# A change to a kernel

A Trainium2 kernel in raw Bass. Each change is traced through the code before it is run; then its result is given, and at the end why.

## The inputs

From the reference program:

~~~python
D_MODEL = 1024
BATCH = 1
SEQ = 512
DEPTH = 1
CHUNK = 64
NORM_EPS = 1e-6
N_HEADS_A = 4
HEAD_DIM_A = 128
KEY_DIM_A = N_HEADS_A * HEAD_DIM_A
VAL_DIM_A = N_HEADS_A * HEAD_DIM_A
CONV_WIDTH = 4
CONV_DIM = 2 * KEY_DIM_A + VAL_DIM_A
N_Q_HEADS_B = 8
N_KV_HEADS_B = 2
GQA_GROUP = N_Q_HEADS_B // N_KV_HEADS_B
HEAD_DIM_B = 64
Q_DIM_B = N_Q_HEADS_B * HEAD_DIM_B
KV_DIM_B = N_KV_HEADS_B * HEAD_DIM_B
WINDOW = 128
WINDOW_CHUNKS = WINDOW // CHUNK
IN_PROJ_WIDTHS = (CONV_DIM, VAL_DIM_A, N_HEADS_A, N_HEADS_A, Q_DIM_B, KV_DIM_B, KV_DIM_B, D_MODEL, D_MODEL)
IN_PROJ_DIM = sum(IN_PROJ_WIDTHS)
N_EXPERT_GROUPS = 4
EXPERTS_PER_GROUP = 4
N_EXPERTS = N_EXPERT_GROUPS * EXPERTS_PER_GROUP
TOP_K_IN_GROUP = 2
D_FF_EXPERT = 256
kernel_name = "hybrid_deltanet_swa_hmoe_block"
_drawn_inputs = setup_inputs
def setup_inputs(seed: int = 0) -> dict:
    key = jax.random.key(seed)
    ks = jax.random.split(key, 20)
    f32 = jnp.float32
    L = DEPTH
    def dense(k, shape, fan_in):
        return jax.random.normal(k, shape, f32) * fan_in ** -0.5
    def gain(k, shape):
        return 1.0 + 0.02 * jax.random.normal(k, shape, f32)
    dt = jnp.exp(jax.random.uniform(ks[5], (L, N_HEADS_A), f32, jnp.log(1e-3), jnp.log(1e-1)))
    return {
        "x": jax.random.normal(ks[0], (BATCH, SEQ, D_MODEL), f32),
        "norm_mix_w": gain(ks[1], (L, D_MODEL)),
        "w_in": dense(ks[2], (L, D_MODEL, IN_PROJ_DIM), D_MODEL),
        "conv_w": dense(ks[3], (L, CONV_WIDTH, CONV_DIM), CONV_WIDTH),
        "a_log": jnp.log(jax.random.uniform(ks[4], (L, N_HEADS_A), f32, 1.0, 16.0)),
        "dt_bias": dt + jnp.log(-jnp.expm1(-dt)),
        "delta_norm_w": gain(ks[6], (L, HEAD_DIM_A)),
        "sinks": 0.5 * jax.random.normal(ks[7], (L, N_Q_HEADS_B), f32),
        "w_out_a": dense(ks[8], (L, VAL_DIM_A, D_MODEL), VAL_DIM_A),
        "w_out_b": dense(ks[9], (L, Q_DIM_B, D_MODEL), Q_DIM_B),
        "w_out": dense(ks[10], (L, D_MODEL, D_MODEL), D_MODEL),
        "norm_ffn_w": gain(ks[11], (L, D_MODEL)),
        "w_router_group": dense(ks[12], (L, D_MODEL, N_EXPERT_GROUPS), D_MODEL),
        "b_router_group": 0.01 * jax.random.normal(ks[13], (L, N_EXPERT_GROUPS), f32),
        "w_router_expert": dense(ks[14], (L, D_MODEL, N_EXPERTS), D_MODEL),
        "b_router_expert": 0.01 * jax.random.normal(ks[15], (L, N_EXPERTS), f32),
        "w_gate": dense(ks[16], (L, N_EXPERTS, D_MODEL, D_FF_EXPERT), D_MODEL),
        "w_up": dense(ks[17], (L, N_EXPERTS, D_MODEL, D_FF_EXPERT), D_MODEL),
        "w_down": dense(ks[18], (L, N_EXPERTS, D_FF_EXPERT, D_MODEL), D_FF_EXPERT),
        "norm_final_w": gain(ks[19], (D_MODEL,)),
    }
def setup_inputs(seed=0):
    import zlib
    import numpy as np
    out = dict(_drawn_inputs(seed))
    spreads = {}
    factors = {'norm_mix_w': 2.678,
     'delta_norm_w': 12.297,
     'sinks': 64.0,
     'b_router_group': 54.081,
     'b_router_expert': 38.696,
     'norm_final_w': 8.067,
     'norm_ffn_w': 8.0}
    for name, (base, spread) in spreads.items():
        noise = np.random.default_rng([zlib.crc32(name.encode()), seed]).standard_normal(out[name].shape)
        drawn = base * np.exp(spread * noise) if base else spread * noise
        out[name] = __import__('jax').numpy.asarray(drawn.astype(out[name].dtype))
    for name, factor in factors.items():
        out[name] = (out[name] * factor).astype(out[name].dtype)
    return out
~~~

## The kernel

This version passes the check below. Parts that the changes do not touch are left out, as marked.

~~~python
from contextlib import ExitStack
import numpy as np
import concourse.bass as bass
from concourse import mybir
F32 = mybir.dt.float32
F32R = mybir.dt.float32r
ALU = mybir.AluOpType
ACT = mybir.ActivationFunctionType
AX = mybir.AxisListType
P = 128
D = 1024
S = 512
KT = D // P
TT = S // P
CHUNK = 64
HA, DA = 4, 128
KEYS_A = HA * DA
CONV = 3 * KEYS_A
TAPS = 4
HB, DB = 8, 64
KVB = 2
GRP = HB // KVB
WIN = 3 * CHUNK
NG, EG = 4, 4
NE = NG * EG
FF = 256
EPS = 1e-6
NEG = -1.0e30
C_Z = CONV
C_BA = C_Z + KEYS_A
C_QB = C_BA + 2 * HA
C_KV = C_QB + HB * DB
C_GA = C_KV + 2 * KVB * DB
C_GB = C_GA + D
U = 2048
RING = 2
U_SIDE = 9
U_BRANCH = U_SIDE + 2 + 8
U_OUT = U_BRANCH + 4
UNITS_PRE = U_OUT + 4
ITEMS = 2 * U_SIDE
Z_ITEMS = KEYS_A // P
SIDE_ITEMS = 2 * (U_BRANCH - U_SIDE)
CONV_ITEMS = CONV // P
NORM_ITEMS = 2 * HA
KIND_G, KIND_U, KIND_D = 0, 1, 2
OVER = 2 * S // P - 1
UNITS = NE + OVER
EXPERT_RING = 8
UH = U // 2
BF16 = mybir.dt.bfloat16
I32 = mybir.dt.int32
EMPTY = 8192.0
def build(nc, a, out):
    ctx = ExitStack()
    cursor = [16512]
    def at(name, shape, dt, offset):
        return nc.alloc_sbuf_tensor_at(name, shape, dt, offset=offset)
    def region(nbytes):
        o = cursor[0]
        cursor[0] += (nbytes + 31) // 32 * 32
        return o
    def new(name, shape, dt=F32):
        return at(name, shape, dt, region(int(np.prod(shape[1:])) * 4))
    with ctx:
        def sem(name):
            return ctx.enter_context(nc.semaphore(name))
# ... lines 68 to 123 left out
        eraw = [at(f"ew_raw{i}", [P, UH], F32, (r_g if i < 6 else r_b) + 4096 * (i % 6)) for i in range(EXPERT_RING)]
# ... lines 125 to 146 left out
        def rt(name, shape, dt=F32):
            o = rt_at[0]
            rt_at[0] += (int(np.prod(shape[1:])) * 4 + 31) // 32 * 32
            return at(name, shape, dt, o)
# ... lines 151 to 163 left out
        over = rt("count_over", [P, NE, 3])
# ... lines 165 to 167 left out
        dpos = rt("extra_position_of_choice", [P, 2 * TT])
        zf = rt("extra_shifted", [P, OVER, 2 * TT])
        zq = rt("extra_rank", [P, OVER + 1, 2 * TT], BF16)
        past = rt("extra_past", [P, OVER, NE])
        pex = rt("extra_expert", [P, OVER])
        idf = rt("row_index_f", [P, 4, 2])
        assert rt_at[0] <= r_o + 4 * TT * D + 64, rt_at[0] - r_o
# ... lines 175 to 200 left out
        rw_raw = new("router_raw", [P, KT, NG + NE])
        prio = new("index_priority", [P, EG])
        before = new("earlier_tokens", [P, P])
        row_i = new("index_row_i", [P, P], I32)
        part_i = new("partition_i", [P, 1], I32)
        slot_n = new("extra_numbers", [P, OVER])
        slot_c = new("extra_offsets", [P, OVER])
        tile_n = new("unit_thresholds", [P, 3])
        upto = new("up_to_expert", [P, NE, NE])
        tokq = new("tile_code", [P, TT])
        idv = at("token_codes", [P, TT, NE, 4], BF16, region(TT * NE * 4 * 2))
        ovid = [at(f"extra_token_codes{k}", [P, TT, 4], BF16, region(TT * 4 * 2)) for k in range(2)]
        ue = new("extra_expert_i", [P, OVER], I32)
        ridx = new("row_index", [P, UNITS + 1, 2], I32)
        brg = new("router_bias", [P, NG + NE])
        row_rep = at("index_row_repeated", [P, P, 16], BF16, tri_at)
        assert cursor[0] <= 229368, cursor[0]
        ps = [ctx.enter_context(nc.psum_tensor(f"bank{i}", [P, S], F32)) for i in range(8)]
        x_in = [sem(f"x_in{t}") for t in range(TT)]
        small_in = sem("small_in")
        raw_in = [sem(f"raw_in{i}") for i in range(RING)]
        dve_step, act_step, pool_step = sem("dve_step"), sem("act_step"), sem("pool_step")
        consts = sem("consts_ready")
        eps_set = sem("eps_set")
        hi_done, lo_done = sem("w_hi_done"), sem("w_lo_done")
# ... lines 226 to 253 left out
        mg_ps, sg_done, mul_done = sem("merge_ps"), sem("gate_sigmoid"), sem("gate_product")
        mg_hi, mg_lo = sem("merged_hi_done"), sem("merged_lo_done")
        x2_in, out_used, y_done = sem("x_again"), sem("out_proj_ps"), sem("residual_done")
        ssq2, t_scaled, tt_ps, hf_act, hf_dve = sem("ssq2"), sem("ffn_scaled"), sem("ffn_F_ps"), sem("ffn_F_even"), sem("ffn_F_odd")
        lgf_ps, lgf_done, lg_ps = sem("router_F_ps"), sem("router_F_done"), sem("router_ps")
        gd_in, gd_out, ed_in, ed_out = (sem("group_arg"), sem("group_exp_done"), sem("pair_arg"), sem("pair_exp_done"))
        rows_out, route_consts = sem("ffn_rows_out"), sem("route_consts")
        sel_done, rank_ps, experts_known = sem("chosen_done"), sem("rank_ps"), sem("extra_experts_known")
        hot_done, ids_ps, ids_done = sem("rank_onehot_done"), sem("row_codes_ps"), sem("row_index_done")
        xg_in = [sem(f"unit_tokens_in{i}") for i in range(2)]
        ot_out = [sem(f"unit_rows_out{i}") for i in range(2)]
        eraw_in = [sem(f"ew_raw_in{i}") for i in range(EXPERT_RING)]
        ehi_done, elo_done = sem("ew_hi_done"), sem("ew_lo_done")
        xt_ps, xs_hi_done, xs_lo_done = sem("unit_in_ps"), sem("unit_in_hi_done"), sem("unit_in_lo_done")
        gu_ps, gsilu, hid_done, hidt_ps = sem("gate_up_ps"), sem("gate_silu_done"), sem("hidden_done"), sem("hidden_F_ps")
        hid_hi, hid_lo, dn_ps, ot_done = sem("hidden_hi_done"), sem("hidden_lo_done"), sem("down_ps"), sem("unit_out_done")
        pair_in = [sem(f"expert_rows_in{t}") for t in range(TT)]
        tok_added = sem("y_added")
        fin_done, stored = sem("final_done"), sem("stored")
        w_in = a["w_in"][0].rearrange("(k p) n -> p k n", p=P)
        def unit_sources(u):
            r = raw[u % RING][:, :].rearrange("p (k n) -> p k n", k=KT)
            if u < 6:
                return [(r, w_in[:, :, 256 * u:256 * (u + 1)])]
            if u < 8:
                q = w_in[:, :, C_QB:C_QB + HB * DB].rearrange("p k (g j c) -> p k j g c", g=KVB, j=GRP)
                return [(r[:, :, 128 * i + 64 * g:128 * i + 64 * g + 64], q[:, :, 2 * (u - 6) + i, g, :])
                        for i in range(2) for g in range(KVB)]
            if u < U_BRANCH:
                v = u - U_SIDE
                if v < 0:
                    o = C_KV
                elif v < 2:
                    o = C_Z + 256 * v
                else:
                    o = (C_GA, C_GB)[v % 2] + 256 * ((v - 2) // 2)
                return [(r, w_in[:, :, o:o + 256])]
            if u < U_OUT:
                cs = slice(256 * (u - U_BRANCH), 256 * (u - U_BRANCH + 1))
                return [(r[:, 0:4, :], a["w_out_a"][0].rearrange("(k p) n -> p k n", p=P)[:, :, cs]),
                        (r[:, 4:8, :], a["w_out_b"][0].rearrange("(k p) n -> p k n", p=P)[:, :, cs])]
            n_, kh = divmod(u - U_OUT, 2)
            return [(raw[u % RING][:, :].rearrange("p (k n) -> p k n", k=4),
                     a["w_out"][0].rearrange("(k p) n -> p k n", p=P)[:, 4 * kh:4 * kh + 4, 512 * n_:512 * (n_ + 1)])]
        def unit_dmas(u):
            return len(unit_sources(u))
        def raw_value(u):
            return 16 * sum(unit_dmas(v) for v in range(u % RING, u + 1, RING))
        def bc_mid(ap, n):
            return ap.unsqueeze(1).broadcast_to([ap.shape[0], n, ap.shape[1]])
        def bc_last(ap, n):
            return ap.unsqueeze(2).broadcast_to([ap.shape[0], ap.shape[1], n])
        def bank4(i):
            return ps[i][:, :].rearrange("p (h c) -> p h c", h=4)
        def side_bank(f):
            return ps[f % 2 + (6 if f < Z_ITEMS else 0)]
        def branch_bank(j, r):
            return ps[4 * ((j + 1) % 2) + r]
        def code_bank(b):
            return ps[5] if b % 2 else ps[7]
        def hid_bank(u):
            return ps[4][:, FF * (u % 2):FF * (u % 2) + FF].rearrange("p (f c) -> p f c", f=2)
        block = ctx.enter_context(nc.Block())
        def out_count(n_, kh, t=TT - 1):
            return (TT + 1) * n_ + (t + 2 if kh else 1)
        def wait_used(eng, v):
            if v < U_SIDE:
                eng.wait_ge(proj_ps, 2 * (v + 1))
            elif v < U_BRANCH:
                eng.wait_ge(side_ps, 2 * (v - U_SIDE + 1))
            elif v < U_OUT:
                eng.wait_ge(mg_ps, 4 * (v - U_BRANCH + 1))
            else:
                eng.wait_ge(out_used, out_count(*divmod(v - U_OUT, 2)))
        def place(kind, u, half=1):
            if kind == KIND_G:
                c = 3 * u - 2 if u > 1 else 2 * u
            elif kind == KIND_U:
                c = 3 * u if u > 1 else 2 * u + 1
            else:
                c = 3 * u + 5 if u < UNITS - 2 else 3 * UNITS - (UNITS - u)
            n = 2 * c + half
            return n % EXPERT_RING, n // EXPERT_RING + 1, n + 1
        def halves(gu, kind):
            return [gu[:, kind, KT // 2 * h:KT // 2 * (h + 1), :].rearrange("p k f -> p (k f)") for h in range(2)]
        h_rows = nc.dram_tensor("ffn_rows", (S, D), F32)
        o_rows = nc.dram_tensor("expert_rows_hbm", (2 * S, D), F32)
        w_gate_v = a["w_gate"][0].rearrange("e (p k) f -> e p (k f)", p=P)
        w_up_v = a["w_up"][0].rearrange("e (p k) f -> e p (k f)", p=P)
        w_down_v = a["w_down"][0].rearrange("e (f p) d -> e p f d", p=P)
        kv_ = lambda r: r[:, :].rearrange("p (k n) -> p k n", k=KT)
        def norms_at(i):
            behind = (6, 8, 10, 12, 13, 14, 15, 16)
            return [behind.index(i)] if i in behind else []
        @block.sync
        def _(sp):
            for t in range(TT):
                sp.dma_start(x[:, t, :], a["x"][0, t * P:(t + 1) * P, :]).then_inc(x_in[t], 16)
            sp.dma_start(rows[0:8, :], a["norm_mix_w"][0].rearrange("(k p) -> k p", p=P)).then_inc(small_in, 16)
            sp.dma_start(rows[8:56, :], a["conv_w"][0].rearrange("j (i p) -> (j i) p", p=P)).then_inc(small_in, 16)
            sp.dma_start(rows[56:57, :], a["delta_norm_w"]).then_inc(small_in, 16)
            sp.dma_start(ba_raw[:, :, :], w_in[:, :, C_BA:C_BA + 8]).then_inc(small_in, 16)
            sp.dma_start(dtb[:, :], a["dt_bias"].to_broadcast([P, HA])).then_inc(small_in, 16)
# ... lines 357 to 360 left out
            sp.dma_start(rw_raw[:, :, 0:NG], a["w_router_group"][0].rearrange("(p k) n -> p k n", k=KT)).then_inc(small_in, 16)
            sp.dma_start(rw_raw[:, :, NG:], a["w_router_expert"][0].rearrange("(p k) n -> p k n", k=KT)).then_inc(small_in, 16)
            for u in range(UNITS_PRE):
                if u >= RING:
                    sp.wait_ge(hi_done, u - RING + 1)
                    sp.wait_ge(lo_done, u - RING + 1)
                for dst, src in unit_sources(u):
                    sp.dma_start(dst, src).then_inc(raw_in[u % RING], 16)
            sp.wait_ge(mul_done, 16)
            sp.dma_start(y[:, :, :], a["x"][0].rearrange("(t p) d -> p t d", p=P)).then_inc(x2_in, 16)
            sp.dma_start(nfin[:, :], a["norm_final_w"].rearrange("(o d) -> o d", o=1).to_broadcast([P, D])).then_inc(x2_in, 16)
            sp.dma_start(nffn[:, :], a["norm_ffn_w"].to_broadcast([P, D])).then_inc(x2_in, 16)
            extra = {}
            def load(kind, u):
                if u < NE:
                    e = u
                else:
                    if u not in extra:
                        sp.wait_ge(experts_known, 1)
                        extra[u] = sp.value_load(ue[0:1, u - NE:u - NE + 1], min_val=0, max_val=NE - 1)
                    e = extra[u]
                for half in range(2):
                    slot, _, count = place(kind, u, half)
                    if count > EXPERT_RING:
                        sp.wait_ge(elo_done, count - EXPERT_RING)
                    src = (w_gate_v, w_up_v, w_down_v)[kind][e]
                    src = src[:, half, :] if kind == KIND_D else src[:, UH * half:UH * (half + 1)]
                    sp.dma_start(eraw[slot][:, :], src).then_inc(eraw_in[slot], 16)
            for u in range(2):
                load(KIND_G, u)
                load(KIND_U, u)
            for t in range(TT):
                sp.wait_ge(t_scaled, t + 1)
                sp.dma_start(h_rows[t * P:(t + 1) * P, :], tx[:, t, :, :].rearrange("p k c -> p (k c)")).then_inc(rows_out, 16)
            for u in range(1, UNITS - 1):
                load(KIND_G, u + 1)
                load(KIND_D, u - 1)
                load(KIND_U, u + 1)
            load(KIND_D, UNITS - 2)
            load(KIND_D, UNITS - 1)
            sp.wait_ge(ot_out[(UNITS - 2) % 2], 16 * ((UNITS - 2) // 2 + 1))
            sp.wait_ge(ot_out[(UNITS - 1) % 2], 16 * ((UNITS - 1) // 2 + 1))
            sp.wait_ge(gu_ps, UNITS)
            for t in range(TT):
                for k in range(2):
                    sp.dma_start(pair[k][:, t, :], o_rows[S * k + t * P:S * k + (t + 1) * P, :]).then_inc(pair_in[t], 16)
            for t in range(TT):
                sp.wait_ge(fin_done, t + 1)
# ... lines 409 to 411 left out
        def _(pool):
            n = [0]
            def link(ins):
                n[0] += 1
                ins.then_inc(pool_step, 1)
                pool.wait_ge(pool_step, n[0])
            nc.gpsimd.memset(ones[:, :], 1.0)
            nc.gpsimd.memset(blk[:, :], 0.0)
# ... lines 420 to 430 left out
            for l in range(6):
# ... lines 432 to 434 left out
                n[0] += 1
                pool.wait_ge(pool_step, n[0])
                link(nc.gpsimd.affine_select(out=m, in_=m, compare_op=ALU.is_ge, fill=0.0, base=0,
                                             pattern=[[-2 * b, P // (2 * b)], [0, 2 * b]], channel_multiplier=1))
# ... lines 439 to 444 left out
            nc.gpsimd.memset(wmask[64:128, 0:64], NEG).then_inc(dist_set, 1)
            pool.wait_ge(dist_set, 1)
            link(nc.gpsimd.memset(before[:, :], 1.0))
            link(nc.gpsimd.affine_select(out=before[:, :], in_=before[:, :], compare_op=ALU.is_gt, fill=0.0,
                                         base=0, pattern=[[1, P]], channel_multiplier=-1))
            link(nc.gpsimd.memset(upto[:, :, :], 1.0))
            link(nc.gpsimd.affine_select(out=upto[:, :, :], in_=upto[:, :, :], compare_op=ALU.is_ge, fill=0.0,
                                         base=0, pattern=[[1, NE], [-1, NE]], channel_multiplier=0))
            for i in range(OVER):
                link(nc.gpsimd.memset(slot_n[:, i:i + 1], float(i)))
                link(nc.gpsimd.memset(slot_c[:, i:i + 1], float(P * i + 256)))
            for i in range(3):
                link(nc.gpsimd.memset(tile_n[:, i:i + 1], float(P * (i + 1))))
            for t in range(TT):
                link(nc.gpsimd.memset(tokq[:, t:t + 1], EMPTY / P - t))
                link(nc.gpsimd.memset(idv[:, t, :, 1:2], EMPTY / P - t))
                for k in range(2):
                    link(nc.gpsimd.memset(ovid[k][:, t, 0:1], EMPTY / P - t - TT * k))
                    link(nc.gpsimd.memset(ovid[k][:, t, 1:2], EMPTY / P - t))
            link(nc.gpsimd.iota(part_i[:, :], pattern=[[0, 1]], base=0, channel_multiplier=1))
            nc.gpsimd.iota(row_i[:, :], pattern=[[1, P]], base=-255, channel_multiplier=0).then_inc(route_consts, 1)
            def fetch(u):
                pool.wait_ge(ids_done, 1 + (u // 4 if u < NE else 4 + (u - NE) // 2))
                if u >= 2:
                    pool.wait_ge(xt_ps, u - 1)
                nc.gpsimd.indirect_dma_start(
                    out=xg[u % 2][:, :], out_offset=None, in_=h_rows[:, :],
                    in_offset=bass.IndirectOffsetOnAxis(ap=ridx[:, u, 1:2], axis=0),
                    bounds_check=S - 1, oob_is_err=False).then_inc(xg_in[u % 2], 16)
            def spread(u):
                pool.wait_ge(ot_done, u + 1)
                nc.gpsimd.indirect_dma_start(
                    out=o_rows[:, :], out_offset=bass.IndirectOffsetOnAxis(ap=ridx[:, u, 0:1], axis=0),
                    in_=ot[u % 2][:, :], in_offset=None,
                    bounds_check=2 * S - 1, oob_is_err=False).then_inc(ot_out[u % 2], 16)
            pool.wait_ge(rows_out, 16 * TT)
            for u in range(3):
                fetch(u)
            for u in range(UNITS):
                if u + 3 < UNITS:
                    fetch(u + 3)
                spread(u)
        @block.scalar
        def _(act):
            n = [0]
            def link(ins):
                n[0] += 1
                ins.then_inc(act_step, 1)
                act.wait_ge(act_step, n[0])
            def split_hi(u):
                act.wait_ge(raw_in[u % RING], raw_value(u))
                if u >= RING:
                    wait_used(act, u - RING)
                act.activation(whi[u % RING][:, :], raw[u % RING][:, :], ACT.Copy).then_inc(hi_done, 1)
# ... lines 499 to 511 left out
            def conv_silu(i):
                act.wait_ge(conv_done, i + 1)
                act.activation(fm[:, i, :], cacc[i % 2][:, :], ACT.Silu).then_inc(silu_done, 1)
            def square(i):
                act.wait_ge(silu_done, i + 1)
                if i >= 2:
                    act.wait_ge(norm_ps, i - 1)
                act.activation(sqb[i % 2][:, :], fm[:, i, :], ACT.Square).then_inc(sq_done, 1)
            def norm_root(i):
                act.wait_ge(norm_ps, i + 1)
                if i >= 2:
                    act.wait_ge(norm_done, i - 1)
                act.activation(rsb[i % 2][:, :], ps[2 + i % 2][:, :], ACT.Sqrt, bias=epsb[:, :]).then_inc(root_done, 1)
# ... lines 525 to 554 left out
            def side_copy(f):
                act.wait_ge(side_ps, f + 1)
                if f < Z_ITEMS:
                    dst = fm[:, CONV_ITEMS + f, :]
                else:
                    dst = gt[(f - Z_ITEMS) // 4][:, (f - Z_ITEMS) % 4, :]
                act.activation(dst, side_bank(f)[:, :], ACT.Copy).then_inc(side_evac, 1)
            def probs_exp(a_):
                c0, b = CHUNK if a_ >= 2 else P, a_ % 2
                act.wait_ge(max_done, a_ + 1)
                for h in range(GRP):
                    act.activation(pb[b][:, h, c0:], pb[b][:, h, c0:], ACT.Exp, bias=nmx[b][:, h:h + 1],
                                   accum_out=sms[b][:, h:h + 1])
                act.activation(esk[b][:, :], esk[b][:, :], ACT.Exp).then_inc(exp_done, 1)
# ... lines 569 to 592 left out
            def decay_exps(m):
                act.wait_ge(dec_in, m + 1)
                if m:
                    act.wait_ge(o_ps, m)
                act.activation(d_qd[:, :, :], bank4(2), ACT.Exp).then_inc(egb_done, 1)
                act.activation(d_dec[:, :, :], d_dec[:, :, :], ACT.Exp).then_inc(dec_done, 1)
# ... lines 599 to 635 left out
                split_hi(u)
            def split_expert(kind, u):
                if kind == KIND_D:
                    if u:
                        act.wait_ge(dn_ps, u)
                    dst = [dn_hi[:, h, :] for h in range(2)]
                else:
                    if u >= 2:
                        act.wait_ge(gu_ps, u - 1)
                    dst = halves(gu_hi[u % 2], kind)
                for half in range(2):
                    slot, arrived, _ = place(kind, u, half)
                    act.wait_ge(eraw_in[slot], 16 * arrived)
                    act.activation(dst[half], eraw[slot][:, :], ACT.Copy).then_inc(ehi_done, 1)
            split_expert(KIND_G, 0)
            split_expert(KIND_U, 0)
            for t in range(TT):
                act.wait_ge(y_done, 4 + t + 1)
                if t:
                    act.wait_ge(ssq2, t)
                act.activation(junk[:, :], y[:, t, :], ACT.Square, accum_out=ssq[:, t:t + 1]).then_inc(ssq2, 1)
            for k in range(0, KT, 2):
                act.wait_ge(tt_ps, k + 1)
                act.activation(hf[:, k, :], ps[0][:, :], ACT.Copy).then_inc(hf_act, 1)
            split_expert(KIND_G, 1)
            split_expert(KIND_U, 1)
            act.wait_ge(gd_in, 1)
            act.activation(gex[:, :, :], gex[:, :, :], ACT.Exp).then_inc(gd_out, 1)
            act.wait_ge(ed_in, 1)
            act.activation(dif[:, :], dif[:, :], ACT.Exp).then_inc(ed_out, 1)
            def split_in_hi(u):
                act.wait_ge(xt_ps, u + 1)
                if u >= 2:
                    act.wait_ge(gu_ps, u - 1)
                for h in range(2):
                    act.activation(xs_hi[u % 2][:, 4 * h:4 * h + 4, :], bank4(2 + h), ACT.Copy).then_inc(xs_hi_done, 1)
            def unit_out(u):
                act.wait_ge(dn_ps, u + 1)
                if u >= 2:
                    act.wait_ge(ot_out[u % 2], 16 * (u // 2))
                for h in range(2):
                    ins = act.activation(ot[u % 2][:, S * h:S * (h + 1)], ps[5 + h][:, :], ACT.Copy)
                ins.then_inc(ot_done, 1)
            split_in_hi(0)
            for u in range(UNITS + 1):
                if u:
                    act.wait_ge(gu_ps, u)
                    if u >= 2:
                        act.wait_ge(hid_done, u - 1)
                    act.activation(eg[:, :], ps[(u - 1) % 2][:, 0:FF], ACT.Silu).then_inc(gsilu, 1)
                if 0 < u < UNITS - 1:
                    split_expert(KIND_G, u + 1)
                if u >= 2:
                    unit_out(u - 2)
                if u + 1 < UNITS:
                    split_in_hi(u + 1)
                if u:
                    split_expert(KIND_D, u - 1)
                    act.wait_ge(hidt_ps, u)
                    act.activation(ea_hi[:, :, :], hid_bank(u - 1), ACT.Copy).then_inc(hid_hi, 1)
# ... lines 696 to 704 left out
        def _(dve):
            n = [0]
            def link(ins):
                n[0] += 1
                ins.then_inc(dve_step, 1)
                dve.wait_ge(dve_step, n[0])
            def split_lo(u):
                s = u % RING
                dve.wait_ge(hi_done, u + 1)
                dve.tensor_tensor(wlo[s][:, :], raw[s][:, :], whi[s][:, :].bitcast(F32), ALU.subtract).then_inc(lo_done, 1)
            dve.memset(epsb[:, :], EPS).then_inc(eps_set, 1)
            for t in range(TT):
                dve.wait_ge(ssq_done, t + 1)
                link(dve.reciprocal(rst[:, t:t + 1], rst[:, t:t + 1]))
                dve.tensor_scalar(x[:, t, :], x[:, t, :], rst[:, t:t + 1], None, ALU.mult).then_inc(x_scaled, 1)
            dve.wait_ge(rows_ps, 1)
            dve.tensor_copy(cols[:, :], ps[7][:, 0:57]).then_inc(cols_done, 1)
# ... lines 722 to 738 left out
            def tap(j, i):
                c = KT + j * CONV_ITEMS + i
                return cols[:, c:c + 1]
# ... lines 742 to 754 left out
            def l2_norm(i):
                dve.wait_ge(root_done, i + 1)
                r = rsb[i % 2][:, :]
                link(dve.reciprocal(r, r))
                dve.scalar_tensor_tensor(fm[:, i, :], fm[:, i, :], float(DA) ** -0.5 if i < HA else 1.0, r,
                                         ALU.mult, ALU.mult).then_inc(norm_done, 1)
# ... lines 761 to 805 left out
            def out_lo(m):
                dve.wait_ge(ob_hi_done, m + 1)
                ts = slice(m * P, (m + 1) * P)
                dve.tensor_tensor(ob_lo[:, :, ts], bank4(5), ob_hi[:, :, ts].bitcast(F32), ALU.subtract).then_inc(ob_lo_done, 1)
            score_max(0)
            for a_ in range(2 * TT):
# ... lines 812 to 829 left out
                dve.tensor_tensor(ob_t[:, heads, :], ps[4][:, 0:GRP * DB].rearrange("p (h c) -> p h c", h=GRP),
                                  bc_last(den[v][:, :], DB), ALU.mult).then_inc(ob_ready, 1)
            out_lo(TT - 1)
            def rsqrt(v, y):
                w = y.shape[1]
                i, t = rsq_i[:, 0:w], rsq_t[:, 0:w]
                link(dve.tensor_scalar(i, v.bitcast(mybir.dt.int32), 1, None, ALU.arith_shift_right))
                link(dve.tensor_scalar(y.bitcast(mybir.dt.int32), i, -1.0, float(0x5F3759DF), ALU.mult, ALU.add))
                for _ in range(3):
                    link(dve.tensor_tensor(t, y, y, ALU.mult))
                    link(dve.scalar_tensor_tensor(t, t, -0.5, v, ALU.mult, ALU.mult))
                    link(dve.scalar_tensor_tensor(y, t, 1.5, y, ALU.add, ALU.mult))
# ... lines 842 to 849 left out
            def row_source(m):
                dve.tensor_tensor(d_x[:, :, :], bc_mid(tri[:, :], HA), bc_last(gdt[:, m, :], P), ALU.mult).then_inc(rb_ready, 1)
            def beta_source(m):
                if m:
                    dve.wait_ge(oat_ps, m)
                dve.tensor_tensor(d_c[:, :, :], bc_mid(ident[:, :], HA), bc_last(bta[:, m, :], P), ALU.mult).then_inc(rb_ready, 1)
            def decay_arg(m):
                dve.wait_ge(rb_ps, 2 * m + 1)
                for h in range(HA):
                    ins = dve.scalar_tensor_tensor(d_dec[:, h, :], bank4(2)[:, h, :], gT[:, m, h:h + 1], negm[:, :],
                                                   ALU.subtract, ALU.add)
                ins.then_inc(dec_in, 1)
# ... lines 862 to 864 left out
            for m in range(TT):
# ... lines 866 to 871 left out
                link(dve.tensor_tensor(d_x[:, :, :], d_lt[:, :, :], bc_mid(lvl[:, 0, :], HA), ALU.mult))
                dve.tensor_tensor(d_invT[:, :, :], bc_mid(ident[:, :], HA), d_x[:, :, :], ALU.subtract).then_inc(inv0, 1)
                for l in range(1, 6):
                    if l > 1:
                        dve.wait_ge(x_ps, 5 * m + l - 1)
                    dve.tensor_tensor(d_c[:, :, :], d_lt[:, :, :], bc_mid(lvl[:, l, :], HA), ALU.mult).then_inc(ct_done, 1)
                    if l == 1:
                        dve.wait_ge(kk_ps, 2 * m + 2)
# ... lines 880 to 888 left out
                    if l == 4:
                        dve.wait_ge(kv_ps, 2 * m + 2)
                        dve.tensor_tensor(d_v[:, :, :], bank4(7), bc_last(bta[:, m, :], P), ALU.mult).then_inc(kbv_done, 1)
                    if l == 5:
                        split_lo(U_SIDE + 4 + 2 * m)
# ... lines 894 to 914 left out
                rsqrt(osq[:, :], ors[:, :])
                dve.tensor_tensor(d_c[:, :, :], bank4(7), bc_last(ors[:, :], P), ALU.mult).then_inc(on_done, 1)
                if m + 1 < TT:
                    decay_arg(m + 1)
# ... lines 919 to 945 left out
            for u in range(UNITS_PRE - 2, UNITS_PRE):
                split_lo(u)
            def split_expert_lo(kind, u):
                for half in range(2):
                    slot, _, count = place(kind, u, half)
                    dve.wait_ge(ehi_done, count)
                    if kind == KIND_D:
                        dst, hi = dn_lo[:, half, :], dn_hi[:, half, :]
                    else:
                        dst, hi = halves(gu_lo[u % 2], kind)[half], halves(gu_hi[u % 2], kind)[half]
                    dve.tensor_tensor(dst, eraw[slot][:, :], hi.bitcast(F32), ALU.subtract).then_inc(elo_done, 1)
            dve.wait_ge(route_consts, 1)
            dve.wait_ge(oa_lo_done, TT)
            dve.tensor_copy(row_rep[:, :, :], bc_last(row_i[:, :], 16))
            dve.tensor_copy(idv[:, :, :, 2:3].rearrange("p t e o -> p (t e o)"), part_i[:, :].broadcast_to([P, TT * NE]))
            for k in range(2):
                dve.tensor_copy(ovid[k][:, :, 2:3].rearrange("p t o -> p (t o)"), part_i[:, :].broadcast_to([P, TT]))
            split_expert_lo(KIND_G, 0)
            split_expert_lo(KIND_U, 0)
            dve.wait_ge(x2_in, 48)
            for n_ in range(2):
                for t in range(TT):
                    dve.wait_ge(out_used, out_count(n_, 1, t))
                    o = y[:, t, 512 * n_:512 * (n_ + 1)]
                    dve.tensor_tensor(o, o, ps[4 * (1 - n_) + t][:, :], ALU.add).then_inc(y_done, 1)
            def token_rms(count):
                dve.wait_ge(ssq2, count)
                link(dve.tensor_scalar(ssq[:, :], ssq[:, :], 1.0 / D, EPS, ALU.mult, ALU.add))
                rsqrt(ssq[:, :], rst[:, :])
            token_rms(TT)
# ... lines 976 to 979 left out
            for k in range(1, KT, 2):
                dve.wait_ge(tt_ps, k + 1)
                dve.tensor_copy(hf[:, k, :], ps[1][:, :]).then_inc(hf_dve, 1)
            split_expert_lo(KIND_G, 1)
            split_expert_lo(KIND_U, 1)
            def one_hot(oh, v, vmax, key):
                link(dve.tensor_tensor(key, v, bc_last(vmax, EG), ALU.is_equal))
                link(dve.tensor_tensor(key, key, bc_mid(prio[:, :], TT), ALU.mult))
                link(dve.tensor_reduce(kmx[:, :], key, AX.X, ALU.max))
                link(dve.tensor_tensor(oh, key, bc_last(kmx[:, :], EG), ALU.is_equal))
            def over_experts(ap):
                return ap.unsqueeze(3).broadcast_to([P, TT, NG, EG])
            def over_groups(ap):
                return ap.unsqueeze(2).broadcast_to([P, TT, NG, EG])
            dve.wait_ge(lgf_ps, 1)
            dve.tensor_copy(lgf[:, :], ps[2][0:NG + NE, :]).then_inc(lgf_done, 1)
            dve.wait_ge(lg_ps, 1)
            link(dve.tensor_tensor(lg[:, :, :], ps[3][:, 0:TT * (NG + NE)].rearrange("p (t c) -> p t c", t=TT),
                                   bc_mid(brg[:, :], TT), ALU.add))
            gl = lg[:, :, 0:NG]
            link(dve.tensor_reduce(gmx[:, :], gl, AX.X, ALU.max))
            dve.tensor_tensor(gex[:, :, :], gl, bc_last(gmx[:, :], NG), ALU.subtract).then_inc(gd_in, 1)
            one_hot(goh[:, :, :], gl, gmx[:, :], gkey[:, :, :])
            link(dve.tensor_tensor(eprod[:, :, :, :], lg[:, :, NG:].rearrange("p t (g e) -> p t g e", g=NG),
# ... lines 1004 to 1025 left out
            def one_hots(b):
                if b >= 2:
                    dve.wait_ge(ids_ps, b - 1)
                if b < 4:
                    col = qm[:, 4 * b:4 * b + 4, :].rearrange("p e t -> p (e t)")
                else:
                    col = zq[:, 2 * (b - 4):2 * (b - 4) + 2, :].rearrange("p i c -> p (i c)")
                dve.tensor_tensor(hot[b % 2][:, :, :], row_rep[:, :, :], bc_mid(col, P), ALU.is_equal).then_inc(hot_done, 1)
            def row_ids(b):
                u0, n_u = (4 * b, 4) if b < 4 else (NE + 2 * (b - 4), min(2, UNITS - NE - 2 * (b - 4)))
                dve.wait_ge(ids_ps, b + 1)
                codes = code_bank(b)[:, 3 * u0:3 * (u0 + n_u)].rearrange("p (u c) -> p u c", c=3)
                link(dve.tensor_scalar(idf[:, 0:n_u, :], codes[:, :, 0:2], -float(P), EMPTY, ALU.mult, ALU.add))
                dve.tensor_tensor(ridx[:, u0:u0 + n_u, :], idf[:, 0:n_u, :], codes[:, :, 2:3].broadcast_to([P, n_u, 2]),
                                  ALU.add).then_inc(ids_done, 1)
                dve.wait_ge(ids_done, b + 1)
            one_hots(0)
            one_hots(1)
# ... lines 1044 to 1051 left out
            dve.wait_ge(ed_out, 1)
            link(dve.tensor_scalar(w1[:, :], dif[:, :], 1.0, None, ALU.add))
            link(dve.reciprocal(w1[:, :], w1[:, :]))
            link(dve.tensor_tensor(w1[:, :], w1[:, :], gp[:, :], ALU.mult))
            link(dve.tensor_tensor(w2[:, :], w1[:, :], dif[:, :], ALU.mult))
            row_ids(3)
            def split_in_lo(u):
                for h in range(2):
                    dve.wait_ge(xs_hi_done, 2 * u + h + 1)
                    ins = dve.tensor_tensor(xs_lo[u % 2][:, 4 * h:4 * h + 4, :], bank4(2 + h),
                                            xs_hi[u % 2][:, 4 * h:4 * h + 4, :].bitcast(F32), ALU.subtract)
                ins.then_inc(xs_lo_done, 1)
            def extra_units():
                link(dve.tensor_copy(cnt[:, :], ps[6][:, TT * NE:TT * NE + NE]))
                link(dve.tensor_tensor(over[:, :, :], bc_last(cnt[:, :], 3), bc_mid(tile_n[:, :], NE), ALU.is_gt))
                link(dve.tensor_reduce(ovn[:, :], over[:, :, :], AX.X, ALU.add))
                link(dve.tensor_tensor(eprev[:, :, :], upto[:, :, :], bc_mid(ovn[:, :], NE), ALU.mult))
                link(dve.tensor_reduce(ends[:, :], eprev[:, :, :], AX.X, ALU.add))
                link(dve.tensor_tensor(past[:, :, :], bc_last(slot_n[:, :], NE), bc_mid(ends[:, :], OVER), ALU.is_ge))
                link(dve.tensor_reduce(pex[:, :], past[:, :, :], AX.X, ALU.add))
                dve.tensor_scalar(ue[:, :], pex[:, :], float(NE - 1), None, ALU.min).then_inc(experts_known, 1)
                link(dve.tensor_tensor(obase[:, :], ends[:, :], ovn[:, :], ALU.subtract))
                link(dve.tensor_scalar(obase[:, :], obase[:, :], float(P), 1.0 - P, ALU.mult, ALU.add))
                r3 = rank.rearrange("p (t e) -> p t e", t=TT)
                link(dve.tensor_tensor(hpos[:, :, :], r3, bc_mid(obase[:, :], TT), ALU.add))
                link(dve.scalar_tensor_tensor(fpos[:, :, :], r3, float(P), hpos[:, :, :], ALU.is_ge, ALU.mult))
                link(dve.tensor_tensor(dprod[:, :, :], sel12[:, :, :, :, :].rearrange("p k t g e -> p k (t g e)"),
                                       bc_mid(fpos[:, :, :].rearrange("p t e -> p (t e)"), 2), ALU.mult))
                link(dve.tensor_reduce(dpos[:, :], dprod[:, :, :].rearrange("p k (t e) -> p (k t) e", t=TT), AX.X, ALU.add))
                link(dve.tensor_tensor(zf[:, :, :], bc_mid(dpos[:, :], OVER), bc_last(slot_c[:, :], 2 * TT), ALU.subtract))
                link(dve.tensor_scalar(zq[:, 0:OVER, :], zf[:, :, :], -256.0, -56.0, ALU.max, ALU.min))
                for b in range(4, 8):
                    one_hots(b)
# ... lines 1085 to 1087 left out
            split_in_lo(0)
            dve.memset(zq[:, OVER:, :], 0.0)
            for u in range(UNITS + 1):
                if u:
                    dve.wait_ge(gsilu, u)
                    if u >= 3:
                        dve.wait_ge(hidt_ps, u - 2)
                    dve.tensor_tensor(ea[(u - 1) % 2][:, :], eg[:, :], ps[(u - 1) % 2][:, FF:], ALU.mult).then_inc(hid_done, 1)
                if 0 < u < UNITS - 1:
                    split_expert_lo(KIND_G, u + 1)
                if u + 1 < UNITS:
                    split_in_lo(u + 1)
                if u == 0:
                    extra_units()
                if u:
                    split_expert_lo(KIND_D, u - 1)
                    dve.wait_ge(hid_hi, u)
                    dve.tensor_tensor(ea_lo[:, :, :], hid_bank(u - 1), ea_hi[:, :, :].bitcast(F32),
                                      ALU.subtract).then_inc(hid_lo, 1)
                if 0 < u < UNITS - 1:
                    split_expert_lo(KIND_U, u + 1)
            for t in range(TT):
                dve.wait_ge(pair_in[t], 32)
# ... lines 1111 to 1118 left out
        def _(pe):
            def three(out_ap, lhs_hi, lhs_lo, rhs_hi, rhs_lo, first, last):
                pe.matmul(out_ap, lhs_hi, rhs_hi, start=first, stop=False)
                pe.matmul(out_ap, lhs_hi, rhs_lo, start=False, stop=False)
                return pe.matmul(out_ap, lhs_lo, rhs_hi, start=False, stop=last)
# ... lines 1124 to 1143 left out
            def sum_squares(i):
                pe.wait_ge(sq_done, i + 1)
                if i >= 2:
                    pe.wait_ge(root_done, i - 1)
                pe.matmul(ps[2 + i % 2][:, :], ones[:, :], sqb[i % 2][:, :], start=True, stop=True).then_inc(norm_ps, 1)
# ... lines 1149 to 1182 left out
            def scores(a_):
                m, g = a_ // 2, a_ % 2
                d = slice(DB * g, DB * (g + 1))
                c0 = CHUNK if m else P
                if a_:
                    pe.wait_ge(max_done, a_)
                for h in range(GRP):
                    o = ps[h // 2][:, 256 * (h % 2) + c0:256 * (h % 2) + 256]
                    ins = pe.matmul(o, qb[d, h, m * P:(m + 1) * P], kb[d, m * P - P + c0:(m + 1) * P],
                                    start=True, stop=True)
                ins.then_inc(sc_ps, 1)
# ... lines 1194 to 1244 left out
            def tile_front(m):
                ts = slice(m * P, (m + 1) * P)
                pe.wait_ge(rb_ready, 2 * m + 1)
                pe.matmul(ps[2][:, :], ones[:, :], d_x[:, :, :], start=True, stop=True).then_inc(rb_ps, 1)
                for h in range(HA):
                    ins = pe.matmul(bank4(4)[:, h, :], fm[:, HA + h, ts], fm[:, HA + h, ts], start=True, stop=True)
                ins.then_inc(kk_ps, 1)
                for h in range(HA):
                    ins = pe.matmul(bank4(5)[:, h, :], fm[:, HA + h, ts], fm[:, h, ts], start=True, stop=True)
                ins.then_inc(kk_ps, 1)
# ... lines 1255 to 1403 left out
            def unit_in(u):
                pe.wait_ge(xg_in[u % 2], 16 * (u // 2 + 1))
                if u:
                    pe.wait_ge(xs_lo_done, u)
                for k in range(KT):
                    ins = pe.transpose(bank4(2 + k // 4)[:, k % 4, :], xg[u % 2][:, k * P:(k + 1) * P], ident[:, :])
                ins.then_inc(xt_ps, 1)
            def gate_up(u, ks):
                b = u % 2
                for k in ks:
                    ins = three(ps[b][:, :], xs_hi[b][:, k, :], xs_lo[b][:, k, :], gu_hi[b][:, :, k, :], gu_lo[b][:, :, k, :],
                                k == 0, k == KT - 1)
                if ks[-1] == KT - 1:
                    ins.then_inc(gu_ps, 1)
            def hidden_f(u):
                pe.wait_ge(hid_done, u + 1)
                for f in range(2):
                    ins = pe.transpose(hid_bank(u)[:, f, :], ea[u % 2][:, P * f:P * (f + 1)], ident[:, :])
                ins.then_inc(hidt_ps, 1)
            def down(u):
                pe.wait_ge(elo_done, place(KIND_D, u)[2])
                pe.wait_ge(hid_lo, u + 1)
                if u:
                    pe.wait_ge(ot_done, u)
                for n_ in range(2):
                    ns = slice(S * n_, S * (n_ + 1))
                    for f in range(2):
                        ins = three(ps[5 + n_][:, :], ea_hi[:, f, :], ea_lo[:, f, :], dn_hi[:, f, ns], dn_lo[:, f, ns],
                                    f == 0, f == 1)
                ins.then_inc(dn_ps, 1)
            unit_in(0)
            for u in range(UNITS):
                if u + 1 < UNITS:
                    unit_in(u + 1)
                pe.wait_ge(elo_done, place(KIND_U, u)[2])
                pe.wait_ge(xs_lo_done, u + 1)
                if u >= 2:
# ... lines 1441 to 1452 left out
_INS = ["x", "norm_mix_w", "w_in", "conv_w", "a_log", "dt_bias", "delta_norm_w", "sinks", "w_out_a", "w_out_b",
        "w_out", "norm_ffn_w", "w_router_group", "b_router_group", "w_router_expert", "b_router_expert",
        "w_gate", "w_up", "w_down", "norm_final_w"]
def kernel(**inputs):
# ... lines 1457 to 1460 left out
    for name in _INS:
        arr = np.ascontiguousarray(inputs[name])
        arrays[f"in_{name}"] = arr
        args[name] = nc.dram_tensor(f"in_{name}", arr.shape, mybir.dt.from_np(arr.dtype), kind="ExternalInput").ap()
    out = nc.dram_tensor("out_y", (1, S, D), F32, kind="ExternalOutput").ap()
# ... lines 1466 to 1469 left out
~~~

## The check

Each version is built for the chip and then run in the instruction-level simulator with its race detector on. The run must end, and the outputs must be finite and agree with the reference within bounds. A version can fail by a data race, a semaphore race, a deadlock, NaN or inf, wrong values, a read of memory that it has not written, or a refusal by the build. The simulator fills memory that was never written with NaN and refuses most reads of bytes that still belong to an earlier tile. The race detector takes semaphore waits and drains, with what follows from them, as order. Queue order serves between TensorE's matmuls and transposes, except in the row-tile case below; on another engine it does not order a compute instruction's write after an earlier compute instruction's read, whatever the distance. It also counts as data races, when nothing orders them, two engines on one PSUM bank and 32-partition quadrant, reads included; two matmuls from different row tiles of one tiling mode into one bank and quadrant; and two Pool instructions in which different Q7 cores both read or both write the same 16 partitions, the cores being counted from each operand's start partition. A wait on an engine's compute instruction covers its earlier compute instructions. Most reads of SBUF or PSUM bytes last written under another tensor's name are refused, padding included.

## Change 1, to the kernel above

~~~diff
--- before.py
+++ after.py
@@ -46,6 +46,10 @@
 KIND_G, KIND_U, KIND_D = 0, 1, 2
 OVER = 2 * S // P - 1
 UNITS = NE + OVER
+SEQ = [0, 1, 2, 3]
+for _i in range(OVER - 1):
+    SEQ += [NE + _i, 4 + 2 * _i, 5 + 2 * _i]
+SEQ.append(UNITS - 1)
 EXPERT_RING = 8
 UH = U // 2
 BF16 = mybir.dt.bfloat16
@@ -210,7 +214,8 @@
         tokq = new("tile_code", [P, TT])
         idv = at("token_codes", [P, TT, NE, 4], BF16, region(TT * NE * 4 * 2))
         ovid = [at(f"extra_token_codes{k}", [P, TT, 4], BF16, region(TT * 4 * 2)) for k in range(2)]
-        ue = new("extra_expert_i", [P, OVER], I32)
+        wix = new("extra_weight_rows", [P, OVER, 4], I32)
+        wbase = new("weight_row_of_partition", [P, 4])
         ridx = new("row_index", [P, UNITS + 1, 2], I32)
         brg = new("router_bias", [P, NG + NE])
         row_rep = at("index_row_repeated", [P, P, 16], BF16, tri_at)
@@ -263,6 +268,7 @@
         xg_in = [sem(f"unit_tokens_in{i}") for i in range(2)]
         ot_out = [sem(f"unit_rows_out{i}") for i in range(2)]
         eraw_in = [sem(f"ew_raw_in{i}") for i in range(EXPERT_RING)]
+        extra_in = [sem(f"ew_extra_in{i}") for i in range(EXPERT_RING // 2)]
         ehi_done, elo_done = sem("ew_hi_done"), sem("ew_lo_done")
         xt_ps, xs_hi_done, xs_lo_done = sem("unit_in_ps"), sem("unit_in_hi_done"), sem("unit_in_lo_done")
         gu_ps, gsilu, hid_done, hidt_ps = sem("gate_up_ps"), sem("gate_silu_done"), sem("hidden_done"), sem("hidden_F_ps")
@@ -325,6 +331,21 @@
                 eng.wait_ge(mg_ps, 4 * (v - U_BRANCH + 1))
             else:
                 eng.wait_ge(out_used, out_count(*divmod(v - U_OUT, 2)))
+        LOADS = []
+        for c in range(3 * UNITS):
+            if c < 4:
+                owner = c // 2
+            elif c >= 3 * UNITS - 2:
+                owner = c - 2 * UNITS
+            else:
+                owner = ((c + 2) // 3, (c - 5) // 3, c // 3)[(c + 2) % 3]
+            for half in range(2):
+                n = 2 * c + half
+                LOADS.append((owner, n % EXPERT_RING))
+        LOADS = [sum(1 for o, r in LOADS[:i + 1] if r == LOADS[i][1] and (SEQ[o] < NE) == (SEQ[LOADS[i][0]] < NE))
+                 for i in range(len(LOADS))]
+        def raw_sem(u, slot):
+            return eraw_in[slot] if SEQ[u] < NE else extra_in[slot // 2]
         def place(kind, u, half=1):
             if kind == KIND_G:
                 c = 3 * u - 2 if u > 1 else 2 * u
@@ -333,7 +354,7 @@
             else:
                 c = 3 * u + 5 if u < UNITS - 2 else 3 * UNITS - (UNITS - u)
             n = 2 * c + half
-            return n % EXPERT_RING, n // EXPERT_RING + 1, n + 1
+            return n % EXPERT_RING, (16 if SEQ[u] < NE else 32) * LOADS[n], n + 1
         def halves(gu, kind):
             return [gu[:, kind, KT // 2 * h:KT // 2 * (h + 1), :].rearrange("p k f -> p (k f)") for h in range(2)]
         h_rows = nc.dram_tensor("ffn_rows", (S, D), F32)
@@ -341,6 +362,8 @@
         w_gate_v = a["w_gate"][0].rearrange("e (p k) f -> e p (k f)", p=P)
         w_up_v = a["w_up"][0].rearrange("e (p k) f -> e p (k f)", p=P)
         w_down_v = a["w_down"][0].rearrange("e (f p) d -> e p f d", p=P)
+        weight_rows = [w.rearrange("e (r k) f -> (e r) (k f)", k=KT // 2) for w in (a["w_gate"][0], a["w_up"][0])]
+        weight_rows.append(a["w_down"][0].rearrange("e r d -> (e r) d"))
         kv_ = lambda r: r[:, :].rearrange("p (k n) -> p k n", k=KT)
         def norms_at(i):
             behind = (6, 8, 10, 12, 13, 14, 15, 16)
@@ -370,20 +393,14 @@
             sp.dma_start(y[:, :, :], a["x"][0].rearrange("(t p) d -> p t d", p=P)).then_inc(x2_in, 16)
             sp.dma_start(nfin[:, :], a["norm_final_w"].rearrange("(o d) -> o d", o=1).to_broadcast([P, D])).then_inc(x2_in, 16)
             sp.dma_start(nffn[:, :], a["norm_ffn_w"].to_broadcast([P, D])).then_inc(x2_in, 16)
-            extra = {}
             def load(kind, u):
-                if u < NE:
-                    e = u
-                else:
-                    if u not in extra:
-                        sp.wait_ge(experts_known, 1)
-                        extra[u] = sp.value_load(ue[0:1, u - NE:u - NE + 1], min_val=0, max_val=NE - 1)
-                    e = extra[u]
+                if SEQ[u] >= NE:
+                    return
                 for half in range(2):
                     slot, _, count = place(kind, u, half)
                     if count > EXPERT_RING:
                         sp.wait_ge(elo_done, count - EXPERT_RING)
-                    src = (w_gate_v, w_up_v, w_down_v)[kind][e]
+                    src = (w_gate_v, w_up_v, w_down_v)[kind][SEQ[u]]
                     src = src[:, half, :] if kind == KIND_D else src[:, UH * half:UH * (half + 1)]
                     sp.dma_start(eraw[slot][:, :], src).then_inc(eraw_in[slot], 16)
             for u in range(2):
@@ -464,17 +481,31 @@
             link(nc.gpsimd.iota(part_i[:, :], pattern=[[0, 1]], base=0, channel_multiplier=1))
             nc.gpsimd.iota(row_i[:, :], pattern=[[1, P]], base=-255, channel_multiplier=0).then_inc(route_consts, 1)
             def fetch(u):
-                pool.wait_ge(ids_done, 1 + (u // 4 if u < NE else 4 + (u - NE) // 2))
+                c = SEQ[u]
+                pool.wait_ge(ids_done, 1 + (c // 4 if c < NE else 4 + (c - NE) // 2))
                 if u >= 2:
                     pool.wait_ge(xt_ps, u - 1)
                 nc.gpsimd.indirect_dma_start(
                     out=xg[u % 2][:, :], out_offset=None, in_=h_rows[:, :],
-                    in_offset=bass.IndirectOffsetOnAxis(ap=ridx[:, u, 1:2], axis=0),
+                    in_offset=bass.IndirectOffsetOnAxis(ap=ridx[:, c, 1:2], axis=0),
                     bounds_check=S - 1, oob_is_err=False).then_inc(xg_in[u % 2], 16)
+            def load_extra(kind, u):
+                if u >= UNITS or SEQ[u] < NE:
+                    return
+                x_ = SEQ[u] - NE
+                pool.wait_ge(experts_known, 1)
+                for half in range(2):
+                    slot, _, count = place(kind, u, half)
+                    pool.wait_ge(elo_done, count - EXPERT_RING)
+                    c = 2 * (kind == KIND_D) + half
+                    nc.gpsimd.indirect_dma_start(
+                        out=eraw[slot][:, :], out_offset=None, in_=weight_rows[kind],
+                        in_offset=bass.IndirectOffsetOnAxis(ap=wix[:, x_, c:c + 1], axis=0),
+                        bounds_check=2 * P * NE - 1, oob_is_err=False).then_inc(extra_in[slot // 2], 16)
             def spread(u):
                 pool.wait_ge(ot_done, u + 1)
                 nc.gpsimd.indirect_dma_start(
-                    out=o_rows[:, :], out_offset=bass.IndirectOffsetOnAxis(ap=ridx[:, u, 0:1], axis=0),
+                    out=o_rows[:, :], out_offset=bass.IndirectOffsetOnAxis(ap=ridx[:, SEQ[u], 0:1], axis=0),
                     in_=ot[u % 2][:, :], in_offset=None,
                     bounds_check=2 * S - 1, oob_is_err=False).then_inc(ot_out[u % 2], 16)
             pool.wait_ge(rows_out, 16 * TT)
@@ -483,6 +514,11 @@
             for u in range(UNITS):
                 if u + 3 < UNITS:
                     fetch(u + 3)
+                load_extra(KIND_G, u + 4)
+                load_extra(KIND_D, u + 2)
+                load_extra(KIND_U, u + 4)
+                if u == UNITS - 4:
+                    load_extra(KIND_D, UNITS - 1)
                 spread(u)
         @block.scalar
         def _(act):
@@ -645,7 +681,7 @@
                     dst = halves(gu_hi[u % 2], kind)
                 for half in range(2):
                     slot, arrived, _ = place(kind, u, half)
-                    act.wait_ge(eraw_in[slot], 16 * arrived)
+                    act.wait_ge(raw_sem(u, slot), arrived)
                     act.activation(dst[half], eraw[slot][:, :], ACT.Copy).then_inc(ehi_done, 1)
             split_expert(KIND_G, 0)
             split_expert(KIND_U, 0)
@@ -960,6 +996,10 @@
             dve.tensor_copy(idv[:, :, :, 2:3].rearrange("p t e o -> p (t e o)"), part_i[:, :].broadcast_to([P, TT * NE]))
             for k in range(2):
                 dve.tensor_copy(ovid[k][:, :, 2:3].rearrange("p t o -> p (t o)"), part_i[:, :].broadcast_to([P, TT]))
+            link(dve.tensor_copy(wbase[:, 2:3], part_i[:, :]))
+            dve.tensor_scalar(wbase[:, 0:1], wbase[:, 2:3], 2.0, None, ALU.mult)
+            dve.tensor_scalar(wbase[:, 1:2], wbase[:, 2:3], 2.0, 1.0, ALU.mult, ALU.add)
+            dve.tensor_scalar(wbase[:, 3:4], wbase[:, 2:3], float(P), None, ALU.add)
             split_expert_lo(KIND_G, 0)
             split_expert_lo(KIND_U, 0)
             dve.wait_ge(x2_in, 48)
@@ -1069,7 +1109,8 @@
                 link(dve.tensor_reduce(ends[:, :], eprev[:, :, :], AX.X, ALU.add))
                 link(dve.tensor_tensor(past[:, :, :], bc_last(slot_n[:, :], NE), bc_mid(ends[:, :], OVER), ALU.is_ge))
                 link(dve.tensor_reduce(pex[:, :], past[:, :, :], AX.X, ALU.add))
-                dve.tensor_scalar(ue[:, :], pex[:, :], float(NE - 1), None, ALU.min).then_inc(experts_known, 1)
+                dve.scalar_tensor_tensor(wix[:, :, :], bc_last(pex[:, :], 4), 2.0 * P, bc_mid(wbase[:, :], OVER),
+                                         ALU.mult, ALU.add).then_inc(experts_known, 1)
                 link(dve.tensor_tensor(obase[:, :], ends[:, :], ovn[:, :], ALU.subtract))
                 link(dve.tensor_scalar(obase[:, :], obase[:, :], float(P), 1.0 - P, ALU.mult, ALU.add))
                 r3 = rank.rearrange("p (t e) -> p t e", t=TT)
~~~

### Trace

**Step 1. The hunks.**
- Hunk 1: adds `SEQ`, the order in which units are visited.
- Hunk 2: `ue` becomes `wix` [P,7,4] I32, plus `wbase` [P,4].
- Hunk 3: four semaphores `extra_in`.
- Hunk 4: `LOADS` and `raw_sem`.
- Hunk 5: `place` returns a threshold instead of a generation.
- Hunk 6: `weight_rows`, row views for the indirect loads.
- Hunk 7: `load` on the sync queue skips extra units.
- Hunks 8 and 9: `fetch` and `spread` index `ridx` by `SEQ[u]`. `load_extra` on Pool writes `eraw`, with its calls in the Pool loop.
- Hunk 10: the ScalarE wait goes through `raw_sem`.
- Hunk 11: VectorE fills `wbase`.
- Hunk 12: VectorE writes `wix` under `experts_known`.

**Step 2. SEQ.** OVER = 7 and UNITS = 23. Four entries, then six triples (16,4,5) … (21,14,15), then 22, give 23 entries. Extras sit at positions 4, 7, 10, 13, 16, 19, 22. Every unit 0..22 appears once.

**Step 3. Does the owner formula agree with `place`?**
- c = 0..3 gives owners 0,0,1,1, matching G0, U0, G1, U1.
- c = 4 gives 2 (G2), c = 5 gives 0 (D0), c = 6 gives 2 (U2).
- c = 64 gives 22 (G22), c = 65 gives 20 (D20), c = 66 gives 22 (U22).
- c = 67 and 68 give 21 and 22 (D21, D22).

All agree. The comprehension reads the old `LOADS` until it is rebound. The two halves of one c use slots 2(c%4) and 2(c%4)+1, so both raise `extra_in[c%4]`, and the 32 per generation matches two DMAs of 16. ScalarE waits for both halves before reading either, so completion order within one pair is harmless.

**Step 4. Are the weight rows right?** `w_gate_v` puts row 8p+k on partition p. Half h holds k = 4h..4h+3, which is row 2p+h of the view with k = 4, at 256 rows per expert. `wbase` columns 0 and 1 are 2p and 2p+1. For `w_down`, half f is row 128f+p, which columns 2 and 3 give. The selector `2 * (kind == KIND_D) + half` picks these. Each row has 1024 elements, equal to `UH`.

The clamp to NE-1 is gone, so an unused extra has pex = 16 and rows from 4096, past `bounds_check=2 * P * NE - 1` = 4095. With `oob_is_err=False` those rows are skipped, leaving earlier finite weights in a ring slot of the same name. An unused unit's row codes should be out of range for `spread`, though `row_codes` is partly left out.

**Step 5. `wbase` and `wix`.** `wbase[:, 2:3]` is written through `link` before it is read. The other three columns are unlinked, but later `link` waits on this engine cover them before `extra_units`. Both broadcast inputs of the `wix` write are [P,7,4]. The values stay below 2^24, so fp32 is exact. Pool reads `wix` after `pool.wait_ge(experts_known, 1)`. The space grows by 128 bytes (128+32 against 32); the total cannot be formed.

**Step 6. Can the new waits on Pool close a cycle?**
- Pool trip 0: fetch(3), then G4 (c = 10, n = 20, 21) waits for `elo_done` 13 and 14, which is U2 at the end of VectorE trip 1.
- U4 (c = 12) waits for 17 and 18, which is D1 in VectorE trip 2. That trip first needs `split_in_lo(3)`, and fetch(3) is already issued.
- spread(0) follows. Its first dependant is unit_out(2) in ScalarE trip 4.
- Middle, trip u: U(u+4) waits for D(u+1), in VectorE trip u+2. Up to there ScalarE has run only unit_out(u), which needs spread(u-2). fetch(u+3) came earlier.

No cycle appears. Sync skips extras, and its own waits concern entries whose loads are already issued on either queue.

**Step 7. Do the last Pool trips issue each extra load exactly once?**
- `load_extra(KIND_G, u + 4)` and `load_extra(KIND_U, u + 4)` reach position 22 at u = 18, once each.
- `load_extra(KIND_D, u + 2)` gives position 4 at u = 2, position 19 at u = 17, and position 22 at u = 20.
- The added `if u == UNITS - 4: load_extra(KIND_D, UNITS - 1)` fires at u = 19 and also loads D of position 22.

The guard `if u >= UNITS or SEQ[u] < NE` stops neither call: 22 < 23 and SEQ[22] = 22. D22 is therefore loaded twice, into slots 136 % 8 = 0 and 1.

**Step 8. Is the second D22 load ordered after the first?** Both calls wait only for `elo_done` 129 and 130, which is G22, the previous occupant. Between them stands spread(19), whose `pool.wait_ge(ot_done, 20)` concerns ScalarE's output of unit 19. No instruction between them waits for the first pair's `extra_in`. The Trainium skill's DMA page says that two DMAs on one queue or engine are not ordered in their writes, and that only the full completion semaphore is an order. So two writes of `eraw[0]`, and two of `eraw[1]`, are unordered.

**Step 9. And the readers?** ScalarE reads D22 in trip 23 after its `extra_in[0]` wait, and VectorE reads the same slots afterwards. Extra loads on pair 0 have c = 12, 28, 44, 48, 64, 68, so D22 is the sixth and waits for 192. Before D22 the count is 160, and the doubled load takes it to 224. The first pair alone satisfies the wait while the second pair may still be writing under the ScalarE and VectorE reads.

Is there an indirect order? Before that read, unit_out(21) needs `ot_out[1]` at 160, completed by spread(19). spread(19) is issued before the second load, so its completion says nothing of that load. The overwrite against the reads is open too.

**Step 10. Remaining places.** `fetch` keeps its `xg_in` parity by position while indexing `ridx` by unit, and its `ids_done` threshold follows the unit. `spread` does likewise. The sync queue's final `ot_out` counts are by position and unchanged. These hold.

**Step 11. Weighing.** The duplicate D22 load is issued on every schedule, whatever the routing gives. The bytes agree between the two copies, so the values would probably survive, but the detector works from order. The first conflict met is the second indirect DMA writing `eraw[0]` with nothing ordering it after the first, before ScalarE reaches its wait. The overwrite against the reads comes later and ranks second. The forecast is a data race on the expert weight ring at the tail.

Verdict before the run: it fails with a data race (chance of passing: 7 in 100).

### Result

The version failed with a data race.

~~~text
RaceCondition: Single-core race (core 0)
WRITE(ew_raw0_125) without proper synchronization with prior op WRITE(ew_raw0_125) that updates ew_extra_in0 to 176, but this WRITE only waited on ew_extra_in0 >= 160. Both are SDMA packets (numbered per (queue, engine) ring, over the whole run, in the order their producers registered them): prior is packets on SWDGE queue 0 (qPoolDynamic) engines 0,1,2,3,4,5,6,7,8,9,10,11,12,13,14,15 (#82 on engine 0); current is packets on SWDGE queue 0 (qPoolDynamic) engines 0,1,2,3,4,5,6,7,8,9,10,11,12,13,14,15 (#85 on engine 0): same ring (engine 0), but no packet from #82 up to (not including) #85 carrie [cut]
Prior Instruction I-1095 :  PL DMACopy out=[dt.float32@ew_raw0_125_set:[[1024, 128], [1, 1024]]] in=[dt.float32@in_w_down_set:[[1024, 4096], [1, 1024]], dt.int32@extra_weight_rows_238_set+26:[[28, 128], [1, 1]], R[Pool_val_4095_1093]] queue=qPoolDynamic mode=Copy oob_is_err=False cce_op=AluOpType.bypass single_packet=False ant_dge_precooked=False  update:S[ew_extra_in0]+=16
Current Instruction I-1108 :  PL DMACopy out=[dt.float32@ew_raw0_125_set:[[1024, 128], [1, 1024]]] in=[dt.float32@in_w_down_set:[[1024, 4096], [1, 1024]], dt.int32@extra_weight_rows_238_set+26:[[28, 128], [1, 1]], R[Pool_val_4095_1106]] queue=qPoolDynamic mode=Copy oob_is_err=False cce_op=AluOpType.bypass single_packet=False ant_dge_precooked=False  update:S[ew_extra_in0]+=16
~~~

## Trying a fix

Steps 7 and 8 found this fault: I-1095 (#82) and I-1108 (#85) are the doubled D22 load into `eraw[0]`, with `ew_extra_in0` at 176 against a covered 160. The message is cut. A repair must issue D22 once; `load_extra(KIND_D, u + 2)` already does, at `u = 20`.

~~~diff
--- before.py
+++ after.py
@@ -518,6 +518,4 @@
                 load_extra(KIND_D, u + 2)
                 load_extra(KIND_U, u + 4)
-                if u == UNITS - 4:
-                    load_extra(KIND_D, UNITS - 1)
                 spread(u)
         @block.scalar
~~~

One D22 pair now takes `extra_in[0]` from 160 to exactly 192, the count ScalarE awaits, and its `elo_done` waits of 129 and 130 follow the readers of G22. The load moves behind `spread(19)`, but G22 is split in trip 21, whose `unit_out(19)` needs only `spread(17)`, so no cycle closes. No space changes. What remains is the unrun tail: final values, and left-out lines that may reuse the memory. Chance of passing: 90 in 100.

The patched version passed the check.

The pass confirms that one D22 load is enough: the patch cures the fault, takes back no part of the change but the repeated call, and adds no wait. It gives up only the issue of D22 ahead of `spread(19)`. The printed calls show no other unit loaded twice. The pass does not test the other hunks singly, and the patched version was not run on a chip.

## Why change 1 failed

The deciding rule is on the Trainium skill's DMA page: a shared queue or engine does not order the writes of two DMAs; a wait for the first one's full completion count does. Before the change, `load` on the sync queue issued each weight half once.

On a chip the copies carry equal bytes, so the overwrite alone changes nothing. Not run.

The trace in hindsight. Step 7 decided it, by counting the calls that reach position 22; step 8 supplied the missing order, and the result bears it out.

Step 9's second fault, the overwrite open against the reads, is absent from the patched version, where only 32 arrive after 160. That version's pass also supports steps 3 to 6 and 10 as far as the simulator goes. Step 4's remark on unused rows rested on left-out lines: no printed line fills `code_bank` with the row codes. Step 6's last sentence claims more than the code orders: sync may reach its wait for G4 (c = 14 waits for c = 10) before Pool has issued G4. No cycle follows there, since Pool's waits up to G4 do not need that sync load.

To carry over. When loads move to another queue with look-ahead calls and a special call for the tail, list every call for the last units and confirm that each (kind, unit) is issued once. A duplicate inflates the arrival count, and unless it is ordered after the first load's full count, its write of the slot is unordered.
